# A change to a kernel

A Trainium2 kernel in raw Bass. Each change is traced through the code before it is run; then its result is given, and at the end why.

## The inputs

From the reference program:

~~~python
D_MODEL = 1024
BATCH = 1
SEQ = 256
DEPTH = 2
N_META = 16
D_ATTN = 512
D_REC = 512
D_MIX = D_ATTN + D_REC
ATTN_HEADS = 4
ATTN_HEAD_DIM = 64
V_HEAD_DIM = 2 * ATTN_HEAD_DIM
ROPE_DIM = ATTN_HEAD_DIM // 4
ROPE_THETA = 500000.0
REC_BLOCKS = 8
REC_BLOCK_DIM = D_REC // REC_BLOCKS
CONV_WIDTH = 4
LRU_C = 8.0
D_FF = -(-8 * D_MODEL // (3 * 256)) * 256
Q_BLOCK = 128
EPS = 1e-6
N_IN = 3 * D_ATTN + 2 * D_REC
GRID_W = 64
CTX_LEN = 256
NEG_INF = -1e30
MIX_WIDTH = D_MODEL
A_GROUPS = 4
A_CHUNK = 128
A_WIDTH = MIX_WIDTH // 2
A_GDIM = A_WIDTH // A_GROUPS
B_HEADS = 8
B_WIDTH = MIX_WIDTH - A_WIDTH
B_HDIM = B_WIDTH // B_HEADS
NA_ROWS = 8
NA_COLS = 16
NA_QCB = NA_COLS
NA_KCB = 2 * NA_COLS
C_HEADS = 16
C_KV_HEADS = 4
C_HDIM = D_MODEL // C_HEADS
C_QBLOCK = 128
ROPE_THETA_2 = 10000.0
D_FF_2 = 2816
CONV_W = 3
N_EVEN = (DEPTH + 1) // 2
N_ODD = DEPTH // 2
IN_AB = 2 * A_WIDTH + 3 * B_WIDTH
IN_C = (C_HEADS + 2 * C_KV_HEADS) * C_HDIM
_drawn_inputs = setup_inputs
def setup_inputs(seed=0):
    out = dict(first_inputs(seed))
    for name, value in second_inputs(seed + 1).items():
        if name != "x":
            out[name + "_2"] = value
    return out
def setup_inputs(seed=0):
    import zlib
    import numpy as np
    out = dict(_drawn_inputs(seed))
    spreads = {}
    factors = {'q_norm_g': 5.636,
     'k_norm_g': 4.985,
     'lambda_q2': 4.035,
     'subln_g': 3.866,
     'b_rg': 8.0,
     'b_ig': 8.0,
     'rec_norm_g': 3.589,
     'norm_ffn_g': 3.559,
     'a_b_s_2': 46.448,
     'a_v_g_2': 64.0,
     'b_rpb_2': 64.0,
     'c_q_g_2': 64.0,
     'c_k_g_2': 64.0,
     'conv_b_2': 52.867,
     'ctx_2': 3.201,
     'c_ctx_2': 3.305,
     'b_ada_2': 8.0,
     'norm_g_2': 6.278}
    for name, (base, spread) in spreads.items():
        noise = np.random.default_rng([zlib.crc32(name.encode()), seed]).standard_normal(out[name].shape)
        drawn = base * np.exp(spread * noise) if base else spread * noise
        out[name] = __import__('jax').numpy.asarray(drawn.astype(out[name].dtype))
    for name, factor in factors.items():
        out[name] = (out[name] * factor).astype(out[name].dtype)
    return out
~~~

## The kernel

This version passes the check below. Parts that the changes do not touch are left out, as marked.

~~~python
import math
from contextlib import ExitStack
import numpy as np
import concourse.bass as bass
from concourse import mybir
F32 = mybir.dt.float32
F32R = mybir.dt.float32r
ACT = mybir.ActivationFunctionType
ALU = mybir.AluOpType
AX_X = mybir.AxisListType.X
P = 128
D = 1024
KD = D // P
META = 16
SEQ = 256
CTX = 256
T1 = META + SEQ
T2 = SEQ + CTX
# ... lines 19 to 54 left out
    ident = np.eye(P, dtype=np.float32)
    ones = np.ones((P, P), np.float32)
# ... lines 57 to 71 left out
    mirror = np.kron(np.eye(2, dtype=np.float32), np.eye(64, dtype=np.float32)[::-1])
    second = np.concatenate([c2, s2, window, rotation(32, 64, 64), mirror], 1)
    return both, first, second
def parameter_layout():
    at, n = {}, 0
# ... lines 77 to 88 left out
        at[name] = (n, w)
# ... lines 90 to 93 left out
def program(nc, hT, ctxT, params, lamv, wgate, wsb, rpb, c_both, c_first, c_second,
            w_in1, w_out1, w_gu1, w_dn1, w_ada, w_in2, w_out2, w_qkv, w_outc, w_up2, w_dn2, out):
    ctx = ExitStack()
    with ctx:
# ... lines 98 to 100 left out
        def S(name):
            if name not in sems:
                sems[name] = ctx.enter_context(nc.semaphore(name))
            return sems[name]
# ... lines 105 to 111 left out
        Y = sb("Y", 4096)
        tmp = sb("tmp", 5120)
        cboth = sb("cboth", 384)
        cphase = sb("cphase", 2048)
        par = sb("par", NPARAM)
        small = sb("small", 64)
# ... lines 118 to 122 left out
        with nc.sbuf_tensor("big", [P, 2 * FH * 512], F32) as big:
# ... lines 124 to 126 left out
        PA = ctx.enter_context(nc.psum_tensor("PA", [P, 4, 512], F32))
        PB = ctx.enter_context(nc.psum_tensor("PB", [P, 4, 512], F32))
        def tiles(t, start, n, width):
            return t[:, start:start + n * width].rearrange("p (n w) -> p n w", w=width)
        H = tiles(H_t, 0, KD, TH)
        XH, XL = tiles(XH_t, 0, KD, 512), tiles(XL_t, 0, KD, 512)
        XHf = tiles(XH_t.bitcast(F32), 0, KD, 512)
# ... lines 134 to 138 left out
        ident, ones, bones = cboth[:, 0:128], cboth[:, 128:256], cboth[:, 256:384]
# ... lines 140 to 161 left out
        class Linear:
            def __init__(self, kind, src, n, T, rhs, ready, dst=None, tile0=0, kt=KD, ada=None, layer=0):
# ... lines 164 to 179 left out
                self.d0 = take("of_dve", {"add": n * self.outs, "glu": n, "conv": n * self.outs}.get(kind, 0))
                self.h0 = take("hid", n if kind in ("glu", "conv") else 0)
                self.c0 = take("conv", n if kind == "conv" else 0)
                self.next = None
# ... lines 184 to 189 stand in the diff
            def tile(self, i, s, q):
                return self.t0 + self.tps * s + q + 1 + i * (self.step * self.tps)
# ... lines 192 to 194 left out
            def place(self, s, q):
                return (self.u0 + (self.tps * s + q) * self.units) % UNITS * UNIT
# ... lines 197 to 223 left out
        XV = (XH, XL)
# ... lines 225 to 228 left out
        prj2 = tiles(big, 0, 20, 512)
        lins = []
        def linear(*a, **k):
            L = Linear(*a, **k)
            if lins:
                lins[-1].next, L.prev = L, lins[-1]
            lins.append(L)
            return L
        plan = []
# ... lines 238 to 255 left out
            def value(self, name, k):
                return {"n_sq": self.q0 + k + 1, "n_acc": self.a0 + k, "n_pe": self.d0 + k + 1, "n_xn": self.x0 + k + 1,
                        "post": self.p0 + k + 1, "x_ready": self.xr0 + (k + 1) * len(self.groups)}[name]
        def ffn(l, T, kind, w_up, w_dn, dst, ready, ada_up=False, ada_down=False):
            for hf in range(2):
# ... lines 261 to 264 left out
                dn = linear(down_kind, w_dn[l], KD, T, ACTV, lambda k, h0=up.h0: ("hid", h0 + k + 1), dst=dst, kt=FH,
                            tile0=KD * hf, ada=ada_chunks(KD) if ada_down else None)
# ... lines 267 to 273 left out
        def norm(writers, *a, **k):
            n = Norm(*a, alone=not writers, direct=a[0] == "pre" and a[3] is H2, **k)
            for w in writers:
                w.stat = n
            plan.append(("norm", n))
            return n
        writers = []
        for l in range(2):
            n = norm(writers, "pre", l, T1, H1, [(0, T1, ("mixg", l), None)])
            rdy = tiles_ready(n)
            for tile0, n in ((0, 2), (4, 2), (8, 6)):
                a = linear("copy", w_in1[l], n, T1, XV, rdy, dst=prj1, tile0=tile0,
                           ada=ada_chunks(2) if l and tile0 == 0 else None)
# ... lines 287 to 290 left out
            writers = [linear("add", w_out1[l], 2, T1, XV, lambda k, x0=x0: ("x_ready", x0 + (k + 2 if k < 4 else 1)),
                              dst=H1, ada=ada_chunks(2)),
                       linear("add", w_out1[l], 2, T1, XV, all_ready(), dst=H1, tile0=4, ada=ada_chunks(2))]
# ... lines 294 to 300 left out
        for l in range(2):
            both = [(0, SEQ, (l, 0, A_MIX), (0, 0)), (SEQ, T2, (l, 1, A_MIX), (0, 1))]
            T = T2 if l == 0 else SEQ
# ... lines 304 to 321 stand in the diff
            n = norm([n], "pre", l, T, H2, groups)
            w = ffn(l, T, "conv", w_up2, w_dn2, YV, tiles_ready(n), ada_up=l == 0, ada_down=l == 0)
            if l == 0:
                plan.append(("turn", ada_at[0] // 2 - 1))
# ... lines 326 to 383 left out
        c2s = cphase[:, SEQ:2 * SEQ].unsqueeze(1)
        window = cphase[:, 512:768].unsqueeze(1)
        rot2 = cphase[:, 768:896]
        mirror = cphase[:, 896:1024]
# ... lines 388 to 398 stand in the diff
            return (prj2[:, 4 * g:4 * g + 4, 0:SEQ], 4) if g < 2 else (prj2[:, 8:10, :], 2)
        def m3_SQ(g):
            return tiles(big, 6144 + g * 1024, m3_group(g)[1], SEQ if g < 2 else T2)
# ... lines 402 to 476 left out
        def _(pe):
# ... lines 478 to 484 left out
            def linear_pe(L):
# ... lines 486 to 491 left out
                def body(i, s):
# ... lines 493 to 506 left out
                    for oo in range(L.outs):
# ... lines 508 to 510 left out
                        if first(i, o, 4):
                            if L.prev and not L.loop:
                                name, value = L.prev.evacuated(L.prev.n * L.prev.outs - 4 + o)
                                pe.wait_ge(S(name), value)
                        else:
# ... lines 516 to 519 left out
                            elif oo == 0:
                                pe.wait_ge(S("of_act"), L.a0 + s - 1 + i * L.step)
                            else:
                                pe.wait_ge(S("of_dve"), L.d0 + s - 1 + i * L.step)
                        for n in range(L.kt):
                            k = L.order[n]
                            if s == 0 and oo == 0:
                                name, value = L.ready(k)
                                pe.wait_ge(S(name), value)
                            c = w + k * P
                            for m, (W, X) in enumerate(((WH_t, hi), (WH_t, lo), (WL_t, hi))):
# ... lines 531 to 536 stand in the diff
            def norm_pe(n):
                if n.direct:
                    if n.r0:
                        pe.wait_ge(S("n_rt"), n.r0)
                    for k in range(KD):
                        pe.wait_ge(S("n_sq"), n.value("n_sq", k))
# ... lines 543 to 576 left out
            def mix1_pe(l):
# ... lines 578 to 613 left out
                def scores(u):
                    if u >= 2:
                        pe.wait_ge(S("at_m"), 9 * l + u - 1)
                    for c in range(2):
                        r = slice(64 * c, 64 * c + 64)
                        ps = PA[:, 2 * (u % 2) + c, :]
                        if u < 8:
                            h, qb = divmod(u, 2)
                            nk = 128 * qb + 128
                            mm = pe.matmul(ps[:, 0:nk], QQ[r, h, 128 * qb:128 * qb + 128], KK[r, h, 0:nk],
                                           start=True, stop=True)
                        else:
                            for h in range(4):
                                mm = pe.matmul(ps[32 * h:32 * h + 32, 0:T1], QQ[r, h, T1 - TAIL:T1], KK[r, h, :],
                                               start=True, stop=True)
                    mm.then_inc(S("at_s"), 1)
                def turn(u):
                    h, qb = divmod(u, 2)
                    pe.wait_ge(S("at_a"), 9 * l + u + 1)
                    if qb == 0 and h >= 2:
                        pe.wait_ge(S("at_ev"), 5 * l + h - 1)
                    for kb in range(qb + 1 if u < 8 else 3):
                        n = min(128, T1 - 128 * kb)
                        mm = pe.transpose(PB[0:n, h % 2, 128 * (qb + kb):128 * (qb + kb) + 128],
                                          m1_A[u % 2][:, 128 * kb:128 * kb + n], ident)
                    mm.then_inc(S("at_T"), 1)
                def values(h):
# ... lines 641 to 643 left out
                    at = m1_AT[h % 2]
# ... lines 645 to 664 left out
                values(4)
                pe.wait_ge(S("o_sq"), l + 1)
                row_sums(PB[:, 0, :], ones[:, 0:32], TB, "o_sum")
# ... lines 668 to 728 stand in the diff
                    for i in range(4):
                        mm = pe.transpose(PA[:, n, i * 128:(i + 1) * 128], prj2[:, 16 + i, n * 128:(n + 1) * 128], ident)
# ... lines 731 to 754 stand in the diff
                        mm = pe.matmul(ps[:, i, 0:SEQ], rotg2[g // 2], m3_group(g)[0][:, i, 0:SEQ], start=True, stop=True)
                    mm.then_inc(S("m3_rot"), 1)
                pe.wait_ge(S("of_act"), before.a0 + before.n * before.outs)
# ... lines 758 to 774 left out
                for g in range(3):
# ... lines 776 to 782 left out
                    for j in range(4):
                        r = slice(32 * j, 32 * j + 32)
                        o = (PB, PA, PB)[g][:, j, 0:SEQ]
                        pe.matmul(o, spread[r, :], m3_RH[g][r, :], start=True, stop=False)
# ... lines 787 to 803 stand in the diff
                if what == "linear":
# ... lines 805 to 817 left out
        def _(dve):
            count = [0]
            def link(ins):
                count[0] += 1
                ins.then_inc(S("dve_chain"), 1)
                dve.wait_ge(S("dve_chain"), count[0])
# ... lines 824 to 836 left out
            def linear_dve(L):
# ... lines 838 to 842 left out
                def body(i, s):
                    todo = L.freed(i, s)
                    def splits(q):
                        for x in todo[q]:
                            split_lo(*x)
                    if L.kind == "add":
                        for q in range(L.outs):
# ... lines 850 to 852 left out
                            dve.tensor_tensor(L.dst[:, k, 0:T], L.dst[:, k, 0:T], PA[:, (L.b0 + o) % 4, 0:T],
                                              ALU.add).then_inc(S("of_dve"), 1)
# ... lines 855 to 860 left out
                            else:
                                splits(q)
                    elif L.kind == "copy":
                        for q in range(L.outs):
# ... lines 865 to 870 stand in the diff
                        dve.wait_ge(S("out_ready"), L.tile(i, s, 1))
                        dve.tensor_tensor(glu_p[s % 2], glu_g[s % 2], PA[:, (L.b0 + 2 * s + 1) % 4, 0:T],
# ... lines 873 to 905 left out
            def norm_dve(n):
# ... lines 907 to 917 left out
                def scale(k):
# ... lines 919 to 921 left out
                    for a, b, gain, _ in n.groups:
                        g = pcol(gain, k) if isinstance(gain[0], str) else modc(*gain, k)
                        ins = dve.scalar_tensor_tensor(xnb[k % 4][:, a:b], n.src[:, k, a:b], g, rt[:, a:b],
                                                       ALU.mult, ALU.mult)
                    ins.then_inc(S("n_xn"), 1)
                def low(k):
                    for g, (a, b, _, shift) in enumerate(n.groups):
                        dve.wait_ge(S("n_hi"), n.h0 + k * len(n.groups) + g + 1)
                        if shift is None:
                            ins = dve.tensor_tensor(XL[:, k, a:b], xnb[k % 4][:, a:b], XHf[:, k, a:b], ALU.subtract)
                        else:
                            ins = dve.scalar_tensor_tensor(XL[:, k, a:b], xnb[k % 4][:, a:b], shiftc(n.l, shift, k),
# ... lines 934 to 1056 left out
            def mix1_dve(l):
# ... lines 1058 to 1076 left out
                def negmax(u):
                    nk = 128 * (u % 2) + 128 if u < 8 else T1
                    dve.wait_ge(S("at_s"), 9 * l + u + 1)
                    for c in range(2):
                        ps, p = PA[:, 2 * (u % 2) + c, 0:nk], m1_P[u % 2][:, c, 0:nk]
                        if u == 8:
                            mask = tail_mask
                        elif u % 2:
                            ps, p = (x.rearrange("p (b k) -> p b k", k=128) for x in (ps, p))
                            mask = cphase[:, M0:M0 + 2 * T1].rearrange("p (b k) -> p b k", k=T1)[:, :, 0:128]
                        else:
                            mask = tri
                        ins = dve.tensor_tensor_reduce(p, ps, mask, -0.125, 3.0e38, ALU.add, ALU.min,
                                                       mn[u % 2][:, c:c + 1])
                    ins.then_inc(S("at_m"), 1)
# ... lines 1092 to 1113 left out
                dve.reciprocal(m1_row[0], m1_row[0]).then_inc(S("o_rc"), 1)
                dve.wait_ge(S("o_rh"), l + 1)
                dve.tensor_tensor(RL[0], m1_row[0], RHf[0], ALU.subtract).then_inc(S("o_row"), 1)
                def o_low(h):
                    dve.wait_ge(S("o_hi"), 4 * l + h + 1)
                    dve.tensor_tensor(XL[:, h, 0:T1], OB[:, h, :], XHf[:, h, 0:T1], ALU.subtract).then_inc(S("x_ready"), 1)
                for h in range(4):
                    dve.wait_ge(S("o_bc"), 4 * l + h + 1)
                    dve.scalar_tensor_tensor(OB[:, h, :], OB[:, h, :], gsub[:, l:l + 1], o_bank(h)[:, 0:T1],
                                             ALU.mult, ALU.mult).then_inc(S("o_n"), 1)
# ... lines 1124 to 1192 stand in the diff
                last.then_inc(S("rotg2"), 1)
                dve.wait_ge(S("of_act"), qkv2.a0 + qkv2.n * qkv2.outs)
# ... lines 1195 to 1202 left out
                for g in range(3):
# ... lines 1204 to 1211 left out
                    dve.reciprocal(m3_row[g], m3_row[g]).then_inc(S("m3_rc"), 1)
# ... lines 1213 to 1216 left out
                for g in range(3):
                    dve.wait_ge(S("m3_bc"), g + 1)
# ... lines 1219 to 1225 stand in the diff
                elif what == "norm":
                    norm_dve(x)
# ... lines 1228 to 1238 left out
        def _(act):
            count = [0]
            def link(ins):
                count[0] += 1
                ins.then_inc(S("act_chain"), 1)
                act.wait_ge(S("act_chain"), count[0])
# ... lines 1245 to 1253 left out
            def square(n, k, src):
# ... lines 1255 to 1261 left out
                if k == 0:
                    if n.index:
                        act.wait_ge(S("n_sum"), n.index)
                    dst = acc
                else:
                    if k >= 3:
                        act.wait_ge(S("n_acc"), n.value("n_acc", k - 2))
                    dst = sqb[k % 2]
                act.activation(dst[:, 0:n.T], src, ACT.Square).then_inc(S("n_sq"), 1)
            def linear_act(L):
# ... lines 1272 to 1274 left out
                def body(i, s):
# ... lines 1276 to 1278 left out
                    def splits(q):
                        for x in todo[q]:
                            split_hi(*x)
                    if L.ada is not None:
# ... lines 1283 to 1285 left out
                        if half == 1:
# ... lines 1287 to 1290 left out
                            act.activation(ada_rows, PB[:, 1, 0:256], ACT.Copy).then_inc(S("ada_row"), 1)
                    if L.kind in ("copy", "add"):
                        for q in range(L.outs):
                            done(q)
                            if L.kind == "copy":
                                o = L.outs * s + q
                                k = (0 if L.kt == FH else L.tile0) + o + i * (L.outs * st)
# ... lines 1298 to 1303 stand in the diff
                                if not last:
                                    splits(q)
                                act.wait_ge(S("of_dve"), L.d0 + L.outs * s + q + 1)
# ... lines 1307 to 1318 left out
                    elif L.kind == "conv":
                        if not first(i, s, 2) or L.tile0:
                            act.wait_ge(S("hid"), L.h0 + s - 1 + i * st)
                        for x in range(2):
# ... lines 1323 to 1325 left out
                            act.activation(conv[s % 2][x][:, 0:T], PA[:, (L.b0 + o) % 4, 0:T], ACT.Identity,
                                           bias=biasv(L.layer)[:, bass.ds(c, 1)],
                                           scale=tapv(L.layer, 1)[:, bass.ds(c, 1)]).then_inc(S("conv_mid"), 1)
# ... lines 1329 to 1431 left out
            def mix1_act(l, before):
# ... lines 1433 to 1449 left out
                def exps(u):
                    nk = 128 * (u % 2) + 128 if u < 8 else T1
                    act.wait_ge(S("at_m"), 9 * l + u + 1)
                    for c in range(2):
                        p = m1_P[u % 2][:, c, 0:nk]
                        ins = act.activation(p, p, ACT.Exp, bias=mn[u % 2][:, c:c + 1], scale=-1.0,
                                             accum_out=rs[u % 2][:, c:c + 1])
                    ins.then_inc(S("at_e"), 1)
                def evac_T(h):
                    act.wait_ge(S("at_T"), 9 * l + min(2 * h + 2, 9))
                    if h >= 2:
                        act.wait_ge(S("at_o"), 5 * l + h - 1)
                    if h < 4:
                        ins = act.activation(m1_AT[h % 2], PB[:, h % 2, 0:384], ACT.Copy)
                    else:
                        act.activation(m1_AT[0][:, 0:256], PB[:, 0, 0:256], ACT.Copy)
                        ins = act.activation(m1_AT[0][0:T1 - 256, 256:384], PB[0:T1 - 256, 0, 256:384], ACT.Copy)
                    ins.then_inc(S("at_ev"), 1)
# ... lines 1468 to 1489 left out
                act.activation(TB, OB, ACT.Square).then_inc(S("o_sq"), 1)
                act.wait_ge(S("o_sum"), l + 1)
                act.activation(m1_row[0], PB[:, 0, 0:T1], ACT.Sqrt, bias=eps, scale=1.0 / 128).then_inc(S("o_rt"), 1)
                act.wait_ge(S("o_rc"), l + 1)
                act.activation(RH[0], m1_row[0], ACT.Copy).then_inc(S("o_rh"), 1)
# ... lines 1495 to 1557 stand in the diff
                    act.activation(m3_SQ(g), m3_group(g)[0], ACT.Square).then_inc(S("m3_sq"), 1)
                for n in range(2):
                    act.wait_ge(S("v3_T"), n + 1)
                    act.activation(m3_V[:, 2 * n:2 * n + 2, :], PB[:, 2 + n, :].rearrange("p (n c) -> p n c", c=256),
                                   ACT.Copy).then_inc(S("v3_ev"), 1)
                for g in range(3):
                    act.wait_ge(S("m3_sum"), max(g + 1, 2))
                    act.activation(m3_row[g], m3_sums[g], ACT.Sqrt, bias=eps, scale=1.0 / 64).then_inc(S("m3_rt"), 1)
                for g in range(3):
# ... lines 1567 to 1573 stand in the diff
                    linear_act(x)
                    before = x
                elif what == "norm":
# ... lines 1577 to 1588 left out
        def _(pool):
# ... lines 1590 to 1593 left out
            for r in range(4):
                for h in range(8):
                    q2, half = r // 2, r % 2
                    src = bass.AP(rpb.tensor, h * 465 + (7 - r) * 31 + 15 - 63, [[1, 64], [31, 4], [1, 64]])
                    dst = Y[half * 64:half * 64 + 64, (h * 2 + q2) * 256:(h * 2 + q2 + 1) * 256]
# ... lines 1599 to 1664 left out
        "w_in2": tiles_of(i["w_in_ab_2"][0], 0, KD, 2),
# ... lines 1666 to 1681 left out
~~~

## The check

Each version is built for the chip and then run in the instruction-level simulator with its race detector on. The run must end, and the outputs must be finite and agree with the reference within bounds. A version can fail by a data race, a semaphore race, a deadlock, NaN or inf, wrong values, a read of memory that it has not written, or a refusal by the build. The simulator fills memory that was never written with NaN and refuses most reads of bytes that still belong to an earlier tile.

## Change 1, to the kernel above

~~~diff
--- before.py
+++ after.py
@@ -184,6 +184,7 @@
                 self.after = None
                 self.stat = None
                 self.lru = None
+                self.gmlp = False
                 self.order = list(range(kt))
             def chunk(self, s, q):
                 return self.raw0 + self.mul * s, q
@@ -304,18 +305,21 @@
             n = norm(writers, "pre", l, T2, H2, both)
             rdy = tiles_ready(n)
             if l == 0:
-                plan.append(("linear", linear("copy", w_in2, 10, T2, XV, rdy, dst=prj2)))
+                plan.append(("linear", linear("copy", w_in2, 4, T2, XV, rdy, dst=prj2)))
+                rest = linear("copy", w_in2, 6, T2, XV, rdy, dst=prj2, tile0=8)
+                rest.gmlp = True
+                plan.append(("linear", rest))
                 plan.append(("mix2", 0))
-                mixed = lambda k: ("g_ready", k + 1) if k < 4 else ("a_low", 4 * (k - 3))
+                mixed = lambda k: ("g_ready", k + 1) if k < 4 else ("a_low", 2 * (k - 3))
             else:
                 plan.append(("linear", linear("copy", w_qkv, 4, SEQ, XV, rdy, dst=prj2)))
                 plan.append(("linear", linear("copy", w_qkv, 2, T2, XV, rdy, dst=prj2, tile0=8)))
                 plan.append(("mix3", 0))
-                mixed = lambda k: ("a_low", 16 + 2 * (k + 1))
+                mixed = lambda k: ("a_low", 8 + k + 1)
             w = linear("copy", w_out2 if l == 0 else w_outc, 4, T, XV, mixed, dst=YV,
                        ada=ada_chunks(4) if l == 0 else None)
             plan.append(("linear", w))
-            w.after = ("a_low", 16)
+            w.after = ("a_low", 8)
             groups = [(0, SEQ, (l, 0, G_MIX), None), (SEQ, T2, (l, 1, G_MIX), None)][:T // SEQ]
             n = norm([w], "post", l, T, YV, groups)
             groups = [(0, SEQ, (l, 0, A_FFN), (24, 0)), (SEQ, T2, (l, 1, A_FFN), (24, 1))][:T // SEQ]
@@ -388,11 +392,13 @@
         wsT = tiles(cphase, 1024, 4, 128)
         bsb = cphase[:, 1024 + 512:1024 + 1024]
         a_V = tiles(tmp, 0, 4, 512)
-        a_P = [tmp[:, 2048:2560], tmp[:, 2560:3072], big[:, 10240:10752]]
-        a_PT = [tiles(tmp, 3072 + j * 1024, 4, 256) for j in range(2)]
-        a_m, a_s, a_r = ([small[:, c + j:c + j + 1] for j in range(3)] for c in (21, 25, 29))
+        a_P = [[tmp[:, 2048 + (2 * j + c) * 512:2048 + (2 * j + c + 1) * 512] for c in range(2)] for j in range(3)]
+        def a_PT(second, j):
+            at = ((8192, 0), (8192, 6144))[second][j]
+            return [tiles(big, at + c * 1024, 4, 256) for c in range(2)]
+        a_m, a_s, a_r = ([small[:, c + 2 * j:c + 2 * j + 2] for j in range(3)] for c in (21, 27, 40))
         g_mu = g_rt = big[:, 10752:11264]
-        g_sq, g_V = prj2[:, 16:20, :], tiles(big, 8192, 4, 512)
+        g_sq, g_V = tiles(tmp, 0, 4, 512), tiles(tmp, 2048, 4, 512)
         m3_V = tiles(tmp, 0, 4, 256)
         rotg2 = [cphase[:, 1024 + g * P:1024 + (g + 1) * P] for g in range(2)]
         def m3_group(g):
@@ -531,6 +537,8 @@
                                 mm = pe.matmul(PA[:, (L.b0 + o) % 4, 0:T], W[:, c:c + P], X[:, k, 0:T],
                                                start=(n == 0 and m == 0), stop=(n == L.kt - 1 and m == 2))
                         mm.then_inc(S("out_ready"), 1)
+                        if L.gmlp:
+                            gmlp_pe(o)
                     if L.lru:
                         lru_pe(L.lru[0], L.lru[1] + s)
                 repeat(pe, L.n, L.step, body, L.loop)
@@ -668,61 +676,61 @@
                 pe.wait_ge(S("o_row"), l + 1)
                 for h in range(4):
                     spread_rows(o_bank(h), 0, h).then_inc(S("o_bc"), 1)
-            def attend_pe(T0, U, scores, keys, value, place, beside):
-                def turn(u):
-                    pe.wait_ge(S("a_p"), T0 + u + 1)
-                    if u >= 2:
-                        pe.wait_ge(S("a_ev"), T0 + u - 1)
-                    for kb in range(len(keys(u))):
-                        mm = pe.transpose(PA[:, 2 + u % 2, kb * 128:(kb + 1) * 128],
-                                          a_P[u % 3][:, kb * 128:(kb + 1) * 128], ident)
-                    mm.then_inc(S("a_T"), 1)
+            def attend_pe(second, n, scores, keys, value):
+                P0 = 16 * second
+                def turn(p):
+                    for c in range(2):
+                        pe.wait_ge(S("a_p"), 2 * (P0 + p) + c + 1)
+                        if P0 + p:
+                            pe.wait_ge(S("a_ev"), 2 * (P0 + p) + c - 1)
+                        for kb in range(len(keys(p))):
+                            mm = pe.transpose(PB[:, 2 + c, kb * 128:(kb + 1) * 128],
+                                              a_P[p % 3][c][:, kb * 128:(kb + 1) * 128], ident)
+                        mm.then_inc(S("a_T"), 1)
                 def values(v):
-                    pe.wait_ge(S("a_ev"), T0 + 2 * v + 2)
+                    pe.wait_ge(S("a_ev"), 2 * P0 + 4 * v + 4)
                     if v >= 2:
-                        pe.wait_ge(S("a_low"), T0 // 2 + v - 1)
-                    row = place(v)[1]
+                        pe.wait_ge(S("a_low"), P0 // 2 + v - 1)
                     blocks = keys(2 * v)
                     for j, kb in enumerate(blocks):
-                        mm = pe.matmul(PB[row:row + 64, v % 2, 0:256], value(v, kb), a_PT[v % 2][:, j, :],
-                                       start=(j == 0), stop=(j == len(blocks) - 1))
+                        for c in range(2):
+                            mm = pe.matmul(PB[64 * c:64 * c + 64, v % 2, 0:256], value(v, c, kb),
+                                           a_PT(second, v % 2)[c][:, j, :],
+                                           start=(j == 0), stop=(j == len(blocks) - 1))
                     mm.then_inc(S("a_o"), 1)
-                for t in range(U + 3):
-                    if t < U:
+                for t in range(n + 4):
+                    if t < n:
                         scores(t)
-                    if 2 <= t < U + 2:
+                    if 2 <= t < n + 2:
                         turn(t - 2)
                     if t >= 4 and t % 2 == 0:
                         values((t - 4) // 2)
-                    beside(t)
-            def gmlp_pe(t):
-                if t == 1:
+                values(n // 2 - 1)
+            def gmlp_pe(o):
+                if o == 1:
                     pe.wait_ge(S("g_v"), 1)
                     for i in range(4):
                         mm = pe.matmul(PB[:, 2, :], ones, prj2[:, 4 + i, :], start=(i == 0), stop=(i == 3))
                     mm.then_inc(S("g_sum"), 1)
-                elif 5 <= t < 9:
-                    i = t - 5
-                    pe.wait_ge(S("g_sq"), i + 1)
-                    pe.matmul(PB[:, 3, :], ones, g_sq[:, i, :], start=(i == 0), stop=(i == 3)).then_inc(S("g_sum"), 1)
-                elif 17 <= t < 21:
-                    n = t - 17
+                elif o == 2:
+                    for i in range(4):
+                        pe.wait_ge(S("g_sq"), i + 1)
+                        mm = pe.matmul(PB[:, 3, :], ones, g_sq[:, i, :], start=(i == 0), stop=(i == 3))
+                    mm.then_inc(S("g_sum"), 1)
+                elif o == 4:
                     pe.wait_ge(S("g_n"), 4)
-                    if n >= 2:
-                        pe.wait_ge(S("g_ev"), n - 1)
+                    for n in range(4):
+                        for g in range(4):
+                            mm = pe.transpose(PB[:, n, g * 128:(g + 1) * 128],
+                                              prj2[:, 4 + g, n * 128:(n + 1) * 128], ident)
+                        mm.then_inc(S("g_T"), 1)
+                elif o == 5:
+                    pe.wait_ge(S("g_ev"), 4)
                     for g in range(4):
-                        mm = pe.transpose(PB[:, 2 + n % 2, g * 128:(g + 1) * 128],
-                                          prj2[:, 4 + g, n * 128:(n + 1) * 128], ident)
-                    mm.then_inc(S("g_T"), 1)
-                elif 22 <= t < 26:
-                    g = t - 22
-                    pe.wait_ge(S("g_ev"), 4)
-                    if g >= 2:
-                        pe.wait_ge(S("g_b"), g - 1)
-                    for n in range(4):
-                        mm = pe.matmul(PB[:, 2 + g % 2, n * 128:(n + 1) * 128], g_V[:, n, g * 128:(g + 1) * 128],
-                                       wsT[:, g, :], start=True, stop=True)
-                    mm.then_inc(S("g_m"), 1)
+                        for n in range(4):
+                            mm = pe.matmul(PB[:, g, n * 128:(n + 1) * 128], g_V[:, n, g * 128:(g + 1) * 128],
+                                           wsT[:, g, :], start=True, stop=True)
+                        mm.then_inc(S("g_m"), 1)
             def mix2_pe(before):
                 pe.wait_ge(S("of_act"), before.a0 + before.n * before.outs)
                 for n in range(4):
@@ -731,24 +739,28 @@
                     mm.then_inc(S("v2_T"), 1)
                 pe.wait_ge(S("v2_ev"), 4)
                 pe.wait_ge(S("q2_ready"), 1)
-                pe.wait_ge(S("csecond_loaded"), 32)
                 pe.wait_ge(S("bias_ready"), 1)
-                def keys(u):
-                    return range(4) if u % 4 < 2 else range(2, 4)
-                def scores(u):
-                    h, b = divmod(u, 4)
-                    if u >= 2:
-                        pe.wait_ge(S("a2_e"), u - 1)
-                    r = slice(64 * (h % 2), 64 * (h % 2) + 64)
-                    k0 = 128 * keys(u)[0]
-                    mm = pe.matmul(PA[:, u % 2, 0:512 - k0], prj2[r, 8 + h // 2, b * 128:(b + 1) * 128],
-                                   prj2[r, 12 + h // 2, k0:512], start=True, stop=True)
+                pe.wait_ge(S("g_y"), 4)
+                def keys(p):
+                    return range(4) if p % 4 < 2 else range(2, 4)
+                def scores(p):
+                    i, b = divmod(p, 4)
+                    if p >= 2:
+                        pe.wait_ge(S("a2_e"), 2 * p - 2)
+                    k0 = 128 * keys(p)[0]
+                    for c in range(2):
+                        r = slice(64 * c, 64 * c + 64)
+                        mm = pe.matmul(PA[:, 2 * (p % 2) + c, 0:512 - k0], prj2[r, 8 + i, b * 128:(b + 1) * 128],
+                                       prj2[r, 12 + i, k0:512], start=True, stop=True)
                     if b < 2:
-                        mm = pe.matmul(PA[:, u % 2, 0:SEQ], mirror, Y[:, (2 * h + b) * 256:(2 * h + b + 1) * 256],
-                                       start=False, stop=True, skip_group_check=True)
+                        for c in range(2):
+                            h = 2 * i + c
+                            mm = pe.matmul(PA[:, 2 * (p % 2) + c, 0:SEQ], mirror,
+                                           Y[:, (2 * h + b) * 256:(2 * h + b + 1) * 256],
+                                           start=False, stop=True, skip_group_check=True)
                     mm.then_inc(S("a2_s"), 1)
-                attend_pe(0, 32, scores, keys, lambda v, kb: a_V[:, kb, (v // 2) * 64:(v // 2) * 64 + 64],
-                          lambda v: (0, (v // 2) % 2 * 64, 0), gmlp_pe)
+                attend_pe(0, 16, scores, keys,
+                          lambda v, c, kb: a_V[:, kb, (v // 2 * 2 + c) * 64:(v // 2 * 2 + c) * 64 + 64])
             def mix3_pe(before):
                 def rotate(g, ps):
                     for i in range(m3_group(g)[1]):
@@ -787,17 +799,19 @@
                         mm = pe.matmul(o, spread[r, :], m3_RL[g][r, :], start=False, stop=True)
                     mm.then_inc(S("m3_bc"), 1)
                 pe.wait_ge(S("m3_ready"), 3)
-                def scores(u):
-                    j, c, b = u // 4, u // 2 % 2, u % 2
-                    if u >= 2:
-                        pe.wait_ge(S("a3_e"), u - 1)
-                    r = slice(64 * c, 64 * c + 64)
-                    pe.matmul(PA[:, u % 2, :], prj2[r, j, b * 128:(b + 1) * 128], prj2[r, 8 + j // 4, :],
-                              start=True, stop=True).then_inc(S("a3_s"), 1)
-                def value(v, kb):
-                    g = (v // 2) // 4 * 2 + v % 2
+                def scores(p):
+                    j, b = divmod(p, 2)
+                    if p >= 2:
+                        pe.wait_ge(S("a3_e"), 2 * p - 2)
+                    for c in range(2):
+                        r = slice(64 * c, 64 * c + 64)
+                        mm = pe.matmul(PA[:, 2 * (p % 2) + c, :], prj2[r, j, b * 128:(b + 1) * 128],
+                                       prj2[r, 8 + j // 4, :], start=True, stop=True)
+                    mm.then_inc(S("a3_s"), 1)
+                def value(v, c, kb):
+                    g = v // 4 * 2 + c
                     return m3_V[:, kb, g * 64:(g + 1) * 64]
-                attend_pe(32, 32, scores, lambda u: range(4), value, lambda v: (0, v % 2 * 64, 0), lambda t: None)
+                attend_pe(1, 16, scores, lambda p: range(4), value)
             pe.wait_ge(S("cboth_loaded"), 16)
             before = None
             for what, x in plan:
@@ -865,6 +879,8 @@
                             if L.stat:
                                 accumulate(L.stat, L.outs * s + q)
                             splits(q)
+                            if L.gmlp:
+                                gmlp_dve(L.outs * s + q)
                     elif L.kind == "glu":
                         splits(0)
                         dve.wait_ge(S("of_act"), L.a0 + s + 1 + i * st)
@@ -1124,69 +1140,71 @@
                     if h:
                         o_low(h - 1)
                 o_low(3)
-            def gmlp_dve(t):
+            def gmlp_dve(o):
                 VA, UU = prj2[:, 4:8, :], prj2[:, 0:4, :]
-                if t == 2:
+                if o == 1:
                     dve.wait_ge(S("g_sum"), 1)
                     link(dve.tensor_scalar(g_mu, PB[:, 2, :], 1.0 / 512, None, ALU.mult))
-                if 2 <= t < 6:
-                    dve.tensor_tensor(VA[:, t - 2, :], VA[:, t - 2, :], g_mu, ALU.subtract).then_inc(S("g_vc"), 1)
-                elif 10 <= t < 14:
+                    for i in range(4):
+                        dve.tensor_tensor(VA[:, i, :], VA[:, i, :], g_mu, ALU.subtract).then_inc(S("g_vc"), 1)
+                elif o == 2:
                     dve.wait_ge(S("g_rt"), 1)
-                    c = slice((t - 10) * 128, (t - 9) * 128)
-                    dve.reciprocal(g_rt[:, c], g_rt[:, c]).then_inc(S("g_rc"), 1)
-                elif t in (14, 15):
-                    dve.wait_ge(S("g_rc"), 4)
-                    for i in (2 * t - 28, 2 * t - 27):
+                    link(dve.reciprocal(g_rt, g_rt))
+                    for i in range(4):
                         dve.scalar_tensor_tensor(VA[:, i, :], VA[:, i, :], pcol("avg", i), g_rt, ALU.mult,
                                                  ALU.mult).then_inc(S("g_n"), 1)
-                if 23 <= t < 27:
-                    g = t - 23
-                    dve.wait_ge(S("g_m"), g + 1)
+                elif o == 5:
+                    dve.wait_ge(S("csecond_loaded"), 32)
                     dve.wait_ge(S("g_u"), 1)
-                    b = bsb[:, g * 128:(g + 1) * 128].unsqueeze(1).to_broadcast([P, 4, 128])
-                    dve.tensor_tensor(VA[:, g, :].rearrange("p (n t) -> p n t", t=128),
-                                      PB[:, 2 + g % 2, :].rearrange("p (n t) -> p n t", t=128), b,
-                                      ALU.add).then_inc(S("g_b"), 1)
-                    dve.wait_ge(S("g_b"), g + 1)
-                    dve.tensor_tensor(VA[:, g, :], VA[:, g, :], UU[:, g, :], ALU.mult).then_inc(S("g_y"), 1)
-                if 25 <= t < 29:
-                    g = t - 25
-                    dve.wait_ge(S("g_hi"), g + 1)
-                    dve.tensor_tensor(XL[:, g, :], VA[:, g, :], XHf[:, g, :], ALU.subtract).then_inc(S("g_ready"), 1)
+                    for g in range(4):
+                        dve.wait_ge(S("g_m"), g + 1)
+                        b = bsb[:, g * 128:(g + 1) * 128].unsqueeze(1).to_broadcast([P, 4, 128])
+                        dve.tensor_tensor(VA[:, g, :].rearrange("p (n t) -> p n t", t=128),
+                                          PB[:, g, :].rearrange("p (n t) -> p n t", t=128), b,
+                                          ALU.add).then_inc(S("g_b"), 1)
+                    for g in range(4):
+                        dve.wait_ge(S("g_b"), g + 1)
+                        dve.tensor_tensor(VA[:, g, :], VA[:, g, :], UU[:, g, :], ALU.mult).then_inc(S("g_y"), 1)
             def mix2_dve():
-                dve.wait_ge(S("csecond_loaded"), 32)
                 dve.wait_ge(S("rpb_loaded"), 16 * 32)
                 dve.tensor_tensor(tiles(Y, 0, 16, 256), tiles(Y, 0, 16, 256),
                                   window.to_broadcast([P, 16, 256]), ALU.add).then_inc(S("bias_ready"), 1)
-                attend("a2", 0, 32, lambda u: 512 if u % 4 < 2 else 256,
-                       lambda v: (v // 2 // 2 + 4, (v // 2) % 2 * 64, (v % 2) * 256), gmlp_dve)
-            def attend(name, T0, U, width, place, beside):
-                def negmax(u):
-                    dve.wait_ge(S(name + "_s"), u + 1)
-                    if u >= 3:
-                        dve.wait_ge(S(name + "_e"), u - 2)
-                    dve.tensor_reduce(a_m[u % 3], PA[:, u % 2, 0:width(u)], AX_X, ALU.max,
-                                      negate=True).then_inc(S(name + "_m"), 1)
-                def norm(u):
-                    dve.wait_ge(S(name + "_e"), u + 1)
-                    w = width(u)
-                    link(dve.reciprocal(a_r[u % 3], a_s[u % 3]))
-                    dve.tensor_scalar(a_P[u % 3][:, 0:w], a_P[u % 3][:, 0:w], a_r[u % 3], None,
-                                      ALU.mult).then_inc(S("a_p"), 1)
+                def gmlp_low(t):
+                    if 2 <= t < 6:
+                        g = t - 2
+                        dve.wait_ge(S("g_hi"), g + 1)
+                        dve.tensor_tensor(XL[:, g, :], prj2[:, 4 + g, :], XHf[:, g, :],
+                                          ALU.subtract).then_inc(S("g_ready"), 1)
+                attend("a2", 0, 16, lambda p: 512 if p % 4 < 2 else 256, lambda v: (v // 2 + 4, v % 2 * 256), gmlp_low)
+            def attend(name, P0, n, width, place, beside):
+                def negmax(p):
+                    dve.wait_ge(S(name + "_s"), p + 1)
+                    for c in range(2):
+                        if p >= 3:
+                            dve.wait_ge(S(name + "_e"), 2 * p + c - 5)
+                        dve.tensor_reduce(a_m[p % 3][:, c:c + 1], PA[:, 2 * (p % 2) + c, 0:width(p)], AX_X, ALU.max,
+                                          negate=True).then_inc(S(name + "_m"), 1)
+                def norm(p):
+                    dve.wait_ge(S(name + "_e"), 2 * p + 2)
+                    w = width(p)
+                    link(dve.reciprocal(a_r[p % 3], a_s[p % 3]))
+                    for c in range(2):
+                        dve.tensor_scalar(a_P[p % 3][c][:, 0:w], a_P[p % 3][c][:, 0:w], a_r[p % 3][:, c:c + 1], None,
+                                          ALU.mult).then_inc(S("a_p"), 1)
                 def lowv(v):
-                    k, row, col = place(v)
-                    dve.wait_ge(S("a_hi"), T0 // 2 + v + 1)
-                    dve.tensor_tensor(XL[row:row + 64, k, col:col + 256], PB[row:row + 64, v % 2, 0:256],
-                                      XHf[row:row + 64, k, col:col + 256], ALU.subtract).then_inc(S("a_low"), 1)
-                for t in range(U + 4):
-                    if t < U:
+                    k, col = place(v)
+                    dve.wait_ge(S("a_hi"), P0 // 2 + v + 1)
+                    dve.tensor_tensor(XL[:, k, col:col + 256], PB[:, v % 2, 0:256],
+                                      XHf[:, k, col:col + 256], ALU.subtract).then_inc(S("a_low"), 1)
+                for t in range(n + 4):
+                    if t < n:
                         negmax(t)
-                    if 1 <= t <= U:
+                    if 1 <= t <= n:
                         norm(t - 1)
                     if t >= 5 and t % 2 == 1:
                         lowv((t - 5) // 2)
                     beside(t)
+                lowv(n // 2 - 1)
             def mix3_dve():
                 for g, gain in enumerate((cqg8, pcol("ckg"))):
                     last = dve.tensor_scalar(rotg2[g], rot2, gain, None, ALU.mult)
@@ -1219,7 +1237,7 @@
                     dst = m3_group(g)[0] if g < 2 else tiles(big, 8 * 512, 4, SEQ)
                     dve.tensor_tensor(dst, tiles(tmp, 1024 + g * 1024, 4, SEQ), (PB, PA, PB)[g][:, :, 0:SEQ],
                                       ALU.mult).then_inc(S("m3_ready"), 1)
-                attend("a3", 32, 32, lambda u: 512, lambda v: (v // 2, v % 2 * 64, 0), lambda t: None)
+                attend("a3", 16, 16, lambda p: 512, lambda v: (v, 0), lambda t: None)
             for what, x in plan:
                 if what == "linear":
                     linear_dve(x)
@@ -1298,6 +1316,10 @@
                                 if L.stat:
                                     square(L.stat, k, PA[:, (L.b0 + o) % 4, 0:T])
                                 act.activation(L.dst[:, k, 0:T], PA[:, (L.b0 + o) % 4, 0:T], ACT.Copy).then_inc(S("of_act"), 1)
+                                if L.gmlp:
+                                    splits(q)
+                                    gmlp_act(o, L)
+                                    continue
                             elif L.stat:
                                 k = (0 if L.kt == FH else L.tile0) + L.outs * s + q
                                 last = k == KD - 1
@@ -1495,63 +1517,69 @@
                 for h in range(4):
                     act.wait_ge(S("o_n"), 4 * l + h + 1)
                     act.activation(XH[:, h, 0:T1], OB[:, h, :], ACT.Copy).then_inc(S("o_hi"), 1)
-            def attend_act(name, T0, U, place, kbs, beside):
-                def exps(u):
-                    act.wait_ge(S(name + "_m"), u + 1)
-                    if u >= 3:
-                        act.wait_ge(S("a_T"), T0 + u - 2)
-                    w = kbs(u) * 128
-                    act.activation(a_P[u % 3][:, 0:w], PA[:, u % 2, 0:w], ACT.Exp, bias=a_m[u % 3],
-                                   accum_out=a_s[u % 3]).then_inc(S(name + "_e"), 1)
-                def evac_T(u):
-                    v = u // 2
-                    act.wait_ge(S("a_T"), T0 + u + 1)
-                    if v >= 2:
-                        act.wait_ge(S("a_o"), T0 // 2 + v - 1)
-                    n = kbs(u)
-                    act.activation(a_PT[v % 2][:, 0:n, (u % 2) * 128:(u % 2) * 128 + 128],
-                                   PA[:, 2 + u % 2, 0:n * 128].rearrange("p (n t) -> p n t", t=128),
-                                   ACT.Copy).then_inc(S("a_ev"), 1)
+            def attend_act(name, P0, n, place, kbs, beside):
+                def exps(p):
+                    w = kbs(p) * 128
+                    for c in range(2):
+                        act.wait_ge(S(name + "_m"), 2 * p + c + 1)
+                        if p >= 3:
+                            act.wait_ge(S("a_T"), 2 * (P0 + p) + c - 5)
+                        act.activation(a_P[p % 3][c][:, 0:w], PA[:, 2 * (p % 2) + c, 0:w], ACT.Exp,
+                                       bias=a_m[p % 3][:, c:c + 1],
+                                       accum_out=a_s[p % 3][:, c:c + 1]).then_inc(S(name + "_e"), 1)
+                def evac_T(p):
+                    v = p // 2
+                    for c in range(2):
+                        act.wait_ge(S("a_T"), 2 * (P0 + p) + c + 1)
+                        if v >= 2:
+                            act.wait_ge(S("a_o"), P0 // 2 + v - 1)
+                        m = kbs(p)
+                        act.activation(a_PT(P0 // 16, v % 2)[c][:, 0:m, (p % 2) * 128:(p % 2) * 128 + 128],
+                                       PB[:, 2 + c, 0:m * 128].rearrange("p (n t) -> p n t", t=128),
+                                       ACT.Copy).then_inc(S("a_ev"), 1)
                 def high(v):
-                    k, row, col = place(v)
-                    act.wait_ge(S("a_o"), T0 // 2 + v + 1)
-                    act.activation(XH[row:row + 64, k, col:col + 256], PB[row:row + 64, v % 2, 0:256],
-                                   ACT.Copy).then_inc(S("a_hi"), 1)
-                for t in range(U + 4):
-                    if t < U:
+                    k, col = place(v)
+                    act.wait_ge(S("a_o"), P0 // 2 + v + 1)
+                    act.activation(XH[:, k, col:col + 256], PB[:, v % 2, 0:256], ACT.Copy).then_inc(S("a_hi"), 1)
+                for t in range(n + 4):
+                    if t < n:
                         exps(t)
-                    if 2 <= t < U + 2:
+                    if 2 <= t < n + 2:
                         evac_T(t - 2)
-                    if t >= 4 and t % 2 == 0:
-                        high((t - 4) // 2)
+                    if t >= 5 and t % 2 == 1:
+                        high((t - 5) // 2)
                     beside(t)
-            def gmlp_act(t):
-                if 4 <= t < 8:
-                    i = t - 4
-                    act.wait_ge(S("g_vc"), i + 1)
-                    act.activation(g_sq[:, i, :], prj2[:, 4 + i, :], ACT.Square).then_inc(S("g_sq"), 1)
-                elif t == 9:
-                    act.wait_ge(S("g_sum"), 5)
+                high(n // 2 - 1)
+            def gmlp_act(o, L):
+                VA, UU = prj2[:, 4:8, :], prj2[:, 0:4, :]
+                if o == 0:
+                    act.wait_ge(S("of_act"), L.a0)
+                    act.activation(VA, VA, ACT.Gelu_apprx_tanh).then_inc(S("g_v"), 1)
+                    act.activation(UU, UU, ACT.Gelu_apprx_tanh).then_inc(S("g_u"), 1)
+                elif o == 1:
+                    for i in range(4):
+                        act.wait_ge(S("g_vc"), i + 1)
+                        act.activation(g_sq[:, i, :], prj2[:, 4 + i, :], ACT.Square).then_inc(S("g_sq"), 1)
+                elif o == 2:
+                    act.wait_ge(S("g_sum"), 2)
                     act.activation(g_rt, PB[:, 3, :], ACT.Sqrt, bias=eps, scale=1.0 / 512).then_inc(S("g_rt"), 1)
-                elif 18 <= t < 22:
-                    n = t - 18
-                    act.wait_ge(S("g_T"), n + 1)
-                    act.activation(g_V[:, n, :], PB[:, 2 + n % 2, :], ACT.Copy).then_inc(S("g_ev"), 1)
-                elif 24 <= t < 28:
-                    g = t - 24
-                    act.wait_ge(S("g_y"), g + 1)
-                    act.activation(XH[:, g, :], prj2[:, 4 + g, :], ACT.Copy).then_inc(S("g_hi"), 1)
+                elif o == 4:
+                    for n in range(4):
+                        act.wait_ge(S("g_T"), n + 1)
+                        act.activation(g_V[:, n, :], PB[:, n, :], ACT.Copy).then_inc(S("g_ev"), 1)
+                elif o == 8:
+                    act.wait_ge(S("of_act"), L.a0 + 4)
+                    act.activation(prj2[:, 8:12, :], prj2[:, 8:12, :], ACT.Copy, scale=0.125).then_inc(S("q2_ready"), 1)
             def mix2_act(before):
                 act.wait_ge(S("of_act"), before.a0 + before.n * before.outs)
-                VA, UU = prj2[:, 4:8, :], prj2[:, 0:4, :]
-                act.activation(prj2[:, 8:12, :], prj2[:, 8:12, :], ACT.Copy, scale=0.125).then_inc(S("q2_ready"), 1)
                 for n in range(4):
                     act.wait_ge(S("v2_T"), n + 1)
                     act.activation(a_V[:, n, :], PA[:, n, :], ACT.Copy).then_inc(S("v2_ev"), 1)
-                act.activation(VA, VA, ACT.Gelu_apprx_tanh).then_inc(S("g_v"), 1)
-                act.activation(UU, UU, ACT.Gelu_apprx_tanh).then_inc(S("g_u"), 1)
-                attend_act("a2", 0, 32, lambda v: (v // 2 // 2 + 4, (v // 2) % 2 * 64, (v % 2) * 256),
-                           lambda u: 4 if u % 4 < 2 else 2, gmlp_act)
+                def gmlp_high(t):
+                    if t < 4:
+                        act.wait_ge(S("g_y"), t + 1)
+                        act.activation(XH[:, t, :], prj2[:, 4 + t, :], ACT.Copy).then_inc(S("g_hi"), 1)
+                attend_act("a2", 0, 16, lambda v: (v // 2 + 4, v % 2 * 256), lambda p: 4 if p % 4 < 2 else 2, gmlp_high)
             def mix3_act(before):
                 act.wait_ge(S("of_act"), before.a0 + before.n * before.outs)
                 for g in range(3):
@@ -1567,7 +1595,7 @@
                     act.wait_ge(S("m3_rc"), g + 1)
                     act.activation(m3_RH[g], m3_row[g], ACT.Copy).then_inc(S("m3_rh"), 1)
                 act.wait_ge(S("m3_ready"), 3)
-                attend_act("a3", 32, 32, lambda v: (v // 2, v % 2 * 64, 0), lambda u: 4, lambda t: None)
+                attend_act("a3", 16, 16, lambda v: (v, 0), lambda p: 4, lambda t: None)
             before = None
             for idx, (what, x) in enumerate(plan):
                 if what == "linear":
~~~

### Trace

1. Hunks, in order.
 - Linear gets `self.gmlp = False`; the PE, DVE and ACT copy paths call gmlp functions when it is set.
 - Plan: `w_in2` is split into 4 weight tiles and a `rest` of 6 with `tile0=8`; thresholds on `a_low` are halved.
 - Buffers: `a_P` becomes six 512-column slices of `tmp[2048:5120]`. `a_PT` moves into `big`, `g_sq`/`g_V` into `tmp`, and `a_m`/`a_s`/`a_r` become two-column slices of `small`.
 - PE: `attend_pe` handles pairs, turning into PB banks 2 and 3; `gmlp_pe` is keyed on the output index; `mix2_pe` loses `csecond_loaded` and gains `g_y`.
 - DVE and ACT: `attend`, `attend_act`, the gmlp parts and mix2/mix3 follow the same pairing.

2. Plan. The first part yields 8 outputs if a copy tile gives two, so `rest` begins at tile 8 as `tile0=8` says. `before` in mix2 is then `rest`, and `before.a0 + before.n * before.outs` covers both. How a loop repeats `body` is left out; o = 0 to 8 is assumed to occur once each.

3. `small`: slices from 21 end at 27, those from 27 end at 33, those from 40 end at 46. No overlap among them, all below 64. Other users of `small` are left out.

4. Does the gmlp chain deadlock inside `rest`?
 - ACT at o=0 waits `of_act` >= `L.a0`, which is its own earlier work, and raises `g_v`.
 - PE at o=1 waits `g_v` 1 and raises `g_sum`. DVE at o=1 centres VA, giving `g_vc` 4. ACT at o=1 squares.
 - PE at o=2 waits `g_sq` 4 and brings `g_sum` to 2. ACT takes the root, and DVE brings `g_n` to 4.
 - PE at o=4 transposes, ACT at o=4 copies out, PE at o=5 multiplies, and DVE at o=5 consumes.
 - On ACT `splits(q)` precedes `gmlp_act`; on DVE it precedes `gmlp_dve`. The printed waits form no cycle.

5. `tmp` reuse: `g_sq` in `tmp[0:2048]` is read by PE before `g_sum` 2, which ACT awaits before it later writes `a_V` there. `g_V` in `tmp[2048:4096]` is read before `g_m`; `a_P` is written only after `a2_m`, behind PE scores that follow `pe.wait_ge(S("g_y"), 4)`. Ordered.

6. Banks in gmlp: PB 2 is read by DVE for `g_mu`, then rewritten at o=4 after `g_n` 4. PB 3 is read by ACT before `g_rt`, and `g_n` follows. The o=5 writes wait `g_ev` 4. Attention writes PB after `g_y` 4, itself after all `g_b` reads. These close.

7. Constants. Removed from `mix2_pe`: `pe.wait_ge(S("csecond_loaded"), 32)`. Who now orders PE's reads of the second constants?
 - `mirror` (cphase 896:1024) is read in scores after `g_y` 4. DVE produces that after its own `dve.wait_ge(S("csecond_loaded"), 32)` at o=5, so this read is covered transitively.
 - `wsT` (cphase from 1024) is read in `gmlp_pe(5)`, whose only wait is `g_ev` 4. That leads back through `g_T`, `g_n` and `g_rt`, none behind `csecond_loaded`. DVE's wait comes beside the read, not ahead of it.
 The DMA that fills `wsT` is left out. On the printed lines, if `csecond_loaded` covers it as the old PE wait suggests, the DMA write and this PE read are unordered. The Trainium skill (DMA page) gives only the completion semaphore as an ordering, so queue position would not rescue it.

8. Pair attention, first trips on PE (n=16, P0=0). scores(2) waits `a2_e` 2, both exps of pair 0, so PA banks 0 and 1 are free. turn(1), c=0 waits `a_ev` 1, so PB 2 has been copied out. values(0) at t=4 waits `a_ev` 4, raised by evac_T(0) and evac_T(1). values(2) at t=8 waits `a_low` 1, from lowv(0) at DVE t=5. exps(3), c=0 waits `a_T` 1. All consistent.

9. `a_PT` first half: slot 0 at `big` 8192 covers V, already turned under `v2_ev`; slot 1 at 0 covers UU, finished at `g_y` 4. Evacuation of v=2 waits `a_o` 1. In the second half slots are at 8192 and 6144; the printed squares there are read before `m3_ready`. No printed clash.

10. Last trips. The loop is `for t in range(n + 4)`, so t = 0 to 19. `if t >= 4 and t % 2 == 0: values((t - 4) // 2)` gives t=4→0, and so on to t=18→7. There are n/2 = 8 values, 0 to 7, all issued in the loop. What does the line after it, `values(n // 2 - 1)`, issue? It issues values(7) a second time. The old loop ran to U+2 = 34 and ended exactly at v=15, with no tail call.

11. The other engines: ACT at odd t from 5 to 19 ends at high((19-5)/2) = high(7), then calls `high(n // 2 - 1)`, again 7. DVE likewise runs lowv(7) twice. So `a_o`, `a_hi` and `a_low` each rise 9 per attention, not 8.

12. Is the second values(7) ordered after the readers of its bank?
 - It writes PB bank 1, all 128 partitions, columns 0:256. Its waits are `a_ev` >= 32, already met by the first values(7), and `a_low` >= 0 + 7 - 1 = 6.
 - At t=19 PE issues nothing: scores needs t<16, turn needs t<18, and t is odd.
 - The first values(7) raises `a_o` to 8, which releases ACT's high(7), reading `PB[:, 1, 0:256]`. DVE's lowv(7) then reads the same bank.
 - The repeat waits on neither `a_hi` 8 nor `a_low` 8. `a_low` 6 covers only v=5, the previous user of the bank.
 So the repeat's PE write to bank 1 is unordered with ACT's and DVE's reads. The Trainium skill's PSUM page makes simultaneous access by two engines to one bank and quadrant a collision.

13. Does the extra count cause more? In the second attention `a_o` starts at 9, so the wait of high(0), 8 + 0 + 1 = 9, is met before values(0) has run there. `mixed` thresholds on `a_low` from 9 to 16 are likewise met one early. These come later than step 12.

14. Weighing. The repeated values(7) is plain arithmetic on printed lines, and no wait closes it on any schedule. The unguarded `wsT` read would be met earlier in the program, but rests on an unseen load. Both are unordered accesses to the same memory. Nothing printed makes a deadlock or a build refusal come first. The forecast is a data race, with the PB bank 1 conflict as its certain form.

Verdict before the run: it fails with a data race (chance of passing: 6 in 100).

### Result

The version failed with a data race.

~~~text
RaceCondition: Single-core race (core 0)
READ(cphase) without proper synchronization with prior op WRITE(cphase) that updates csecond_loaded to 32, but this READ only waited on csecond_loaded >= 0. The prior op is SDMA packets on SWDGE queue 0 (qPoolDynamic) engines 0,1,2,3,4,5,6,7,8,9,10,11,12,13,14,15 (#1 on engine 0).
Prior Instruction I-16113 :  PL DMACopy out=[dt.float32@cphase_set+1024:[[2048, 128], [1, 1024]]] in=[dt.float32@in_wsb_set:[[1024, 128], [1, 1024]]] queue=qPoolDynamic mode=Copy oob_is_err=True cce_op=AluOpType.bypass single_packet=False ant_dge_precooked=False  update:S[csecond_loaded]+=16
Current Instruction I-5235 :  PE Matmult wait:S[g_ev]>=4 out=[dt.float32@PB_set:[[2048, 128], [1, 128]]] in=[dt.float32@cphase_set+1024:[[2048, 128], [1, 128]], dt.float32@tmp_set+2048:[[5120, 128], [1, 128]]] start_tensor_calc=True stop_tensor_calc=True tile_size=(128, 128) tile_position=(0, 0) 
~~~

## Trying a fix

Step 7 found it: I-16113, a Pool-queue DMA, fills cphase from column 1024; I-5235, the PE matmul waiting g_ev 4, reads wsT there. PE needs csecond_loaded 32 before it. The repeated tail calls of steps 10 to 13 race too, so they go as well.

~~~diff
--- before.py
+++ after.py
@@ -706,5 +706,4 @@
                     if t >= 4 and t % 2 == 0:
                         values((t - 4) // 2)
-                values(n // 2 - 1)
             def gmlp_pe(o):
                 if o == 1:
@@ -726,4 +725,5 @@
                         mm.then_inc(S("g_T"), 1)
                 elif o == 5:
+                    pe.wait_ge(S("csecond_loaded"), 32)
                     pe.wait_ge(S("g_ev"), 4)
                     for g in range(4):
@@ -1205,5 +1205,4 @@
                         lowv((t - 5) // 2)
                     beside(t)
-                lowv(n // 2 - 1)
             def mix3_dve():
                 for g, gain in enumerate((cqg8, pcol("ckg"))):
@@ -1550,5 +1549,4 @@
                         high((t - 5) // 2)
                     beside(t)
-                high(n // 2 - 1)
             def gmlp_act(o, L):
                 VA, UU = prj2[:, 4:8, :], prj2[:, 0:4, :]
~~~

PE now waits for both loads before its first wsT read, and the wait also covers mirror. Without the tail calls a_o, a_hi and a_low rise 8 per attention, as the P0 // 2 offsets and the halved thresholds assume. The loops still issue v from 0 to 7. The risks are a load that depends on later work, and unseen users of tmp, PB or small during rest. Those keep the forecast short of certain. Chance of passing: 77 in 100.

The patched version passed the check.

The pass confirms that the new PE wait orders the `wsT` read after the load, a cure, though the patched version was not run on a chip. PE holds before the `o == 5` matmuls until the load has landed. No run tested the three deleted calls alone; the counts speak for them. "Both loads" and the cover of `mirror` rest on left-out lines and are likely.

## Why change 1 failed

The rule comes from the message and from the Trainium skill's DMA page: data has landed only once the full semaphore increment has arrived. Before the change, `gmlp_pe` ran inside `attend_pe`, behind the wait at the head of `mix2_pe`. Change 1 runs it inside the `rest` linear, ahead of `mix2_pe`, and deletes that wait. A chip could therefore multiply by old bytes (not run).

The trace in hindsight. Step 7 decided it: it named the read, its sole wait and the missing semaphore, inferring the load from the old wait. The result settles that doubt.

Step 14 is false in "with the PB bank 1 conflict as its certain form": the reported pair is the DMA write and PE read of `cphase`. Step 14 itself had placed that read earlier in the program, then set it behind the bank conflict.

The counts of steps 10 to 13 hold on recount: t runs 0 to 19, values 0 to 7 fall inside the loop, the tail repeats 7, `a_low` 6 covers v=5, and `high(0)` of the second attention waits 9. Whether the repeat would be reported is not known, since no run had the new wait with the repeat still in place.

Steps 2 and 9 rested in part on left-out lines.

To carry over. When work moves earlier than a block whose wait covered its constants, check that each read is still ordered after the load, by the reading engine's own wait or by a chain of waits that leads back to one on the load. A wait on the engine that consumes the result does not order that read.
